# A change to a kernel

A Trainium2 kernel in raw Bass. Each change is traced through the code before it is run; then its result is given, and at the end why.

## The inputs

From the reference program:

~~~python
D_MODEL = 1024
BATCH = 1
SEQ = 512
DEPTH = 2
N_MIXERS = 2
N_A_LAYERS = (DEPTH + N_MIXERS - 1) // N_MIXERS
N_B_LAYERS = DEPTH // N_MIXERS
D_FF = 4 * D_MODEL
RMS_EPS = 1e-6
ROPE_THETA = 10000.0
N_MOD = 6
D_RNN = 1280
LRU_BLOCKS = 5
LRU_BLOCK = D_RNN // LRU_BLOCKS
CONV_WIDTH = 4
LRU_C = 8.0
N_HEADS = 16
HEAD_DIM = D_MODEL // N_HEADS
KV_DIM = HEAD_DIM
IDX_HEADS = 8
IDX_DIM = 64
TOPK_MAX = 256
Q_BLOCK = 128
B_WIDTHS = (N_HEADS * HEAD_DIM, KV_DIM, KV_DIM, IDX_HEADS * IDX_DIM, IDX_DIM, IDX_HEADS)
B_IN = sum(B_WIDTHS)
B_SPLITS = tuple(int(v) for v in np.cumsum(B_WIDTHS)[:-1])
GRID_W = 64
CTX_LEN = 256
NORM_EPS = 1e-6
GDN_HEADS = 8
GDN_DK = 64
GDN_DV = 64
GDN_CONV = 5
GDN_CHUNK = 64
GDN_QK_W = GDN_HEADS * GDN_DK
GDN_V_W = GDN_HEADS * GDN_DV
MLA_HEADS = 8
MLA_NOPE = 64
MLA_ROPE = 32
MLA_V = 64
MLA_Q_LORA = 256
MLA_KV_LORA = 128
NA_HEADS = 8
NA_DIM = 64
NA_WIN_H = 8
NA_WIN_W = 16
NA_W = NA_HEADS * NA_DIM
GQA_HEADS = 8
GQA_KV_HEADS = 2
def setup_inputs(seed=0):
    out = dict(first_inputs(seed))
    for name, value in second_inputs(seed + 1).items():
        if name != "x":
            out[name + "_2"] = value
    return out
def setup_inputs(seed=0):
    import zlib
    import numpy as np
    out = dict(_drawn_inputs(seed))
    spreads = {}
    factors = {'norm_mix_g': 3.137,
     'norm_ffn_g': 3.414,
     'a_conv_b': 3.861,
     'a_gate_r_b': 8.0,
     'a_gate_i_b': 8.0,
     'b_q_norm_g': 8.0,
     'b_k_norm_g': 8.0,
     'b_mod_2': 6.067,
     'g_pre_mix_2': 5.113,
     'g_post_mix_2': 7.026,
     'g_pre_ffn_2': 4.87,
     'g_post_ffn_2': 21.812,
     'gdn_a_log_2': 3.469,
     'gdn_out_norm_2': 8.0,
     'mla_q_norm_2': 8.0,
     'mla_w_q_up_2': 3.057,
     'mla_kv_norm_2': 8.0,
     'na_rpb_2': 64.0,
     'gqa_q_norm_2': 21.572,
     'gqa_k_norm_2': 8.0}
    for name, (base, spread) in spreads.items():
        noise = np.random.default_rng([zlib.crc32(name.encode()), seed]).standard_normal(out[name].shape)
        drawn = base * np.exp(spread * noise) if base else spread * noise
        out[name] = jnp.asarray(drawn.astype(out[name].dtype))
    for name, factor in factors.items():
        out[name] = (out[name] * factor).astype(out[name].dtype)
    return out
~~~

## The kernel

This version passes the check below. Parts that the changes do not touch are left out, as marked.

~~~python
from contextlib import ExitStack
import numpy as np
import concourse.bass as bass
from concourse import mybir
F32 = mybir.dt.float32
F32R = mybir.dt.float32r
ALU = mybir.AluOpType
ACT = mybir.ActivationFunctionType
AXX = mybir.AxisListType.X
S, C, ST = 512, 256, 768
NEG = -1.0e30
GONE = -3.0e38
PANEL = 32
NSLOT = 2
SBW = 53000
GROUP = 8
# ... lines 17 to 113 left out
    col = p % 64
# ... lines 115 to 121 left out
        row, cl = (t // 64).astype(np.float32), (t % 64).astype(np.float32)
# ... lines 123 to 137 left out
    def __init__(self, sem, step=1):
        self.sem, self.step, self.n, self.total, self.when = sem, step, 0, 0, {}
    def up(self, *events):
        self.n += self.step
        for ev in events:
            self.when[ev] = self.n
        return self.sem, self.step
    def now(self):
        return self.sem, self.n
class Stage:
    counting = True
    def __init__(self, sem, name):
        self.name = name
        self.pe, self.act, self.dve, self.pool = self.all = [Signal(sem(f"{name}_{x}"))
                                                             for x in ("pe", "act", "dve", "pool")]
    def at(self, *event):
        for s in self.all:
            if event in s.when:
                return s.sem, s.when[event]
        assert Stage.counting, (self.name, event)
        return self.pe.sem, 0
# ... lines 159 to 161 left out
    def __init__(self, e):
        self.e, self.had = e, {}
        self.load = e.dma_start
    def wait_ge(self, sem, value):
        if value > self.had.get(id(sem), 0):
            self.e.wait_ge(sem, value)
            self.had[id(sem)] = value
class TensorLane(Lane):
    def __init__(self, e):
        super().__init__(e)
        self.mm, self.tr = e.matmul, e.transpose
class ScalarLane(Lane):
    def __init__(self, e):
        super().__init__(e)
        self.act, self.tables = e.activation, e.preload_act_table_set
class GpsimdLane(Lane):
    def __init__(self, e):
        super().__init__(e)
        self.tt, self.ts, self.cp, self.memset = e.tensor_tensor, e.tensor_scalar, e.tensor_copy, e.memset
class VectorLane(GpsimdLane):
    def __init__(self, e):
        super().__init__(e)
        self.stt, self.rec, self.red = e.scalar_tensor_tensor, e.reciprocal, e.tensor_reduce
        self.ttr, self.max8, self.replace8, self.scan = e.tensor_tensor_reduce, e.max, e.match_replace, e.tensor_tensor_scan
# ... lines 186 to 191 left out
def col(x, w=128):
    return slice(x * w, (x + 1) * w)
def par(y):
    return slice(64 * y, 64 * y + 64)
# ... lines 196 to 234 left out
class Weights:
    def __init__(self, slots, sems):
        self.plan = weight_plan()
        self.slots, self.sems = slots, sems
        self.npanel = -(-len(self.plan) // PANEL)
        self.where = {t: i for i, t in enumerate(self.plan) if t is not None}
        self.final = {}
        for i, t in enumerate(self.plan):
            if t is not None:
                self.final[i // PANEL, t[0] in SPLIT] = i
        self.fetched = 0
# ... lines 246 to 251 left out
    def done(self, name, k, m, n=1):
        i = self.where[name, k, m] + n - 1
        return [("panel", i // PANEL)] if self.final[i // PANEL, name in SPLIT] == i else []
class Modulation:
    count = 0
    def __init__(self, st, jobs, alloc_tiles, d_ada, sems, early=()):
        self.st, self.jobs, self.d_ada, self.sems, self.early = st, jobs, d_ada, sems, early
        self.slots = alloc_tiles(2, 2048)
        self.products = alloc_tiles(1, 1024)[0] if any(len(j[1]) > 1 for j in jobs) else None
        self.base = Modulation.count - len(early) // 2
        Modulation.count += len(jobs) - len(early) // 2
# ... lines 263 to 268 left out
    def sp(self, e, at):
# ... lines 270 to 276 left out
    def dve(self, v, at, D):
# ... lines 278 to 282 left out
        _, conds, bias, MOD = self.jobs[j]
# ... lines 284 to 298 left out
def program(nc, d_w, d_ada, d_const, d_rope, d_par, d_cond, d_rpb, d_x, d_ctx, d_out):
    with ExitStack() as es:
        with nc.sbuf_tensor("SB", [128, SBW], F32) as SB:
            pass
        PSB = es.enter_context(nc.psum_tensor("PSB", [128, 8 * 512], F32))
        pos = [0]
        def sem(name):
            return es.enter_context(nc.semaphore(name))
        def alloc(n):
            a = SB[:, pos[0]:pos[0] + n]
            pos[0] += n
            assert pos[0] <= SBW, pos[0]
            return a
        def tiles(n, w):
            a = alloc(n * w)
            return [a[:, i * w:(i + 1) * w] for i in range(n)]
        cst, parm = alloc(NCONST), alloc(NPARAM)
        K = {n: cst[:, o:o + w] for n, (o, w) in CONSTS.items()}
        Pm = {n: parm[:, o:o + w] for n, (o, w) in PARAMS.items()}
        ident, ones = K["ident"], K["ones"]
        x0 = pos[0] = -(-pos[0] // 64) * 64
        X = tiles(8, S)
        xc0 = pos[0]
        XC = tiles(8, C)
        XREG = SB[:, x0:x0 + 8 * ST]
        spill = nc.dram_tensor("spill", [128, 8 * ST], F32, kind="Internal").ap()
        w0 = pos[0]
        wslot = tiles(NSLOT, PANEL * 128)
# ... lines 327 to 338 stand in the diff
        with nc.sbuf_tensor("below_ctx", [128, xc0], F32), nc.sbuf_tensor("XCR", [128, 8 * C], F32R) as XCR:
            pass
# ... lines 341 to 368 left out
        def rounded_tiles(name, n, w, at=None):
            if at is None:
                at = pos[0]
                alloc(n * w)
            assert at % 64 == 0
            with ExitStack() as below:
                if at > arena0:
                    below.enter_context(nc.sbuf_tensor(f"{name}_below", [128, at - arena0], F32))
                t = below.enter_context(nc.sbuf_tensor(name, [128, n * w], F32R))
            return [(t[:, i * w:(i + 1) * w].bitcast(F32), t[:, i * w:(i + 1) * w]) for i in range(n)]
        def stage(name, at=arena0):
# ... lines 380 to 388 left out
        LAT, BOTH = [(0, S)], [(0, S), (S, C)]
# ... lines 390 to 399 left out
        def modulation(st, jobs, early=()):
            return Modulation(st, jobs, tiles, d_ada, ada_landed, early)
        def mod_jobs(i, cs, first=0, end=12):
            m = len(cs)
            MOD = MOD1[:, 48 * i:48 * i + 48] if i < 2 else MOD2[:, 96 * (i - 2):96 * (i - 2) + 96]
# ... lines 405 to 407 left out
        def panels(e, name, k, m, ahead=NSLOT):
# ... lines 409 to 418 left out
        def linear(e, st, g0, ring, name, mts, nkt, xs, chunks, ready, m=128, each=None, free=0):
            g = g0
            for i, mt in enumerate(mts):
                if each:
                    each(i)
                for k in range(nkt):
                    t, landed = W.tile(name, k, mt)
                    e.wait_ge(*landed)
                    for c, (lo, n) in enumerate(chunks):
# ... lines 428 to 431 left out
                        done = [("mm", g + c)] if k == nkt - 1 else []
# ... lines 433 to 441 left out
            def __init__(self, st, tiles_, bufs):
                self.st, self.bufs = st, bufs
                self.first = W.where[tiles_[0]]
                self.of = {t: W.where[t] - self.first for t in tiles_}
                assert self.first % GROUP == 0
                self.groups = -(-len(tiles_) // GROUP)
# ... lines 448 to 456 left out
            def act(self, e, A, j):
                if j < self.groups:
                    p, t, (hf, hr, lr) = self.group(j)
                    e.wait_ge(*W.landed(p))
                    if j >= len(self.bufs):
                        e.wait_ge(*self.st.at("group_used", j - len(self.bufs)))
                    e.act(hr, t, ACT.Copy).then_inc(*A.up(("hi", j)))
# ... lines 464 to 494 left out
        def linear3(e, st, g0, ring, sp, name, mts, ks, xs, chunks, ready, each=None, free=0):
# ... lines 496 to 564 left out
        def inv_rms(e, A, r, lo, n, waits, key, count=1024.0):
# ... lines 566 to 578 left out
        def rglru(mod):
            st = stage("rglru")
            P, A, D, G = st.all
            H, SQ = tiles(8, S), tiles(2, S)
# ... lines 583 to 801 left out
        def add_square(v, D, st, acc, t, mt, lo=0, n=S):
# ... lines 803 to 827 left out
        def ffn1(i, mod):
            st = stage(f"ffn1_{i}")
            P, A, D, G = st.all
            H, HID = pairs(8, S), pairs(8, S)
            WS = AHEAD + rounded_tiles(f"ffn1_weights{i}", 1, GROUP * 128)
            T = banks[4:7]
            R, acc = tiles(2, S), alloc(ST)
            SQ = R
# ... lines 836 to 965 left out
            return sp, pe, act, dve, pool
        class QueryParts:
            def __init__(self, st, n, nqb, queries, slots, ready):
                self.st, self.n, self.nqb, self.queries, self.slots, self.ready = st, n, nqb, queries, slots, ready
            def act(self, e, A, h):
                if h < self.n:
# ... lines 972 to 979 stand in the diff
                    y, other = par(h % 2), par(1 - h % 2)
                    hi, *low = self.slots(h)
                    v.wait_ge(*self.st.at("q_hi", h))
                    if low:
                        v.cp(hi[1][other, :], hi[0][y, :]).then_inc(*D.up())
                        v.tt(low[0][1][y, :], self.queries(h)[y, :], hi[0][y, :], ALU.subtract).then_inc(*D.up(("q_lo", h)))
# ... lines 986 to 1014 stand in the diff
                        p, hh, b = self.items[s]
                        h, nk, ns = 2 * p + hh, self.nkeys(b), len(self.score_banks)
                        ps = self.score_banks[s % ns]
                        if s >= ns:
                            e.wait_ge(*st.at("score_read", s - ns))
                        for wq in self.q_ready(h):
                            e.wait_ge(*wq)
                        for lo in range(0, nk, 512):
                            n = min(512, nk - lo)
                            steps = self.passes(h, b, lo, n)
                            for x, (q, k) in enumerate(steps):
# ... lines 1026 to 1032 stand in the diff
                                e.wait_ge(*st.at("tbank", u - 2))
                            for j in range(0, n, 128):
# ... lines 1035 to 1075 stand in the diff
                        mx, m2, s1, s2, rc = self.scratch(s)
                        pb = self.SB_[s % 3]
                        n = self.mask(h, b)
                        e.wait_ge(*st.at("neg_max", s))
                        if s >= 3:
                            e.wait_ge(*st.at("p_read", s - 3))
                        if n is None:
                            e.act(pb[:, 0:nk], ps[:, 0:nk], ACT.Exp, bias=mx, accum_out=s1).then_inc(*A.up(("exp", s), ("score_read", s)))
                        else:
                            n = n[0]
# ... lines 1086 to 1108 stand in the diff
                        mx, m2, s1, s2, rc = self.scratch(s)
                        pb = self.SB_[s % 3]
                        n = self.mask(h, b)
                        v.wait_ge(*st.at("score", s))
# ... lines 1113 to 1119 stand in the diff
                            n, mask, ready = n
                            first = -3.0e38
                            if n < nk:
                                v.red(m2, ps[:, n:nk], AXX, ALU.max).then_inc(*D.up())
                                v.wait_ge(*D.now())
                                first = m2
                            for r in ready:
                                v.wait_ge(*r)
                            v.ttr(pb[:, 0:n], ps[:, 0:n], mask, 1.0, first, ALU.add, ALU.max, mx).then_inc(
# ... lines 1129 to 1154 stand in the diff
                self.SQ, self.RST = SQ, RST
                self.uses = [(i, c) for i in range(len(xs)) for c in range(len(chunks(i)))]
# ... lines 1157 to 1175 left out
            def act(self, e, A, i):
# ... lines 1177 to 1179 left out
                for c, (lo, n) in enumerate(self.chunks(i)):
                    b, _ = self.bank(i, c)
# ... lines 1182 to 1186 left out
            def dve(self, v, D, i):
                st, r = self.st, self.RST[i % len(self.RST)]
                for c, (lo, n) in enumerate(self.chunks(i)):
                    x = self.xs[i][:, lo:lo + n]
                    v.wait_ge(*st.at("head_rms", i, c))
                    v.stt(x, x, self.gain(i), r[:, lo:lo + n], ALU.mult, ALU.mult).then_inc(*D.up(("normed", i)))
        class Rotation:
            def __init__(self, st, bank, T, cos, sin, xs, ready):
                self.st, self.b, self.T, self.cos, self.sin, self.xs, self.ready = st, bank, T, cos, sin, xs, ready
# ... lines 1196 to 1201 left out
            def dve(self, v, D, i):
                st = self.st
                v.wait_ge(*st.at("turn", i))
                if i >= len(self.T):
                    v.wait_ge(*st.at("turned", i - len(self.T)))
                v.tt(self.T[i % len(self.T)], self.b, self.sin, ALU.mult).then_inc(*D.up(("turn_sin", i)))
            def act(self, e, A, i):
                st = self.st
                e.wait_ge(*st.at("turn", i))
                if i >= len(self.T):
                    e.wait_ge(*st.at("turned", i - len(self.T)))
                e.act(self.T[i % len(self.T)], self.b, ACT.Copy).then_inc(*A.up(("turn_sin", i)))
# ... lines 1214 to 1232 left out
        def squares_act(e, A, st, mt, x, acc, SQ, lo=0, n=S):
# ... lines 1234 to 1236 left out
        def dsa(mod):
            st = stage("dsa")
            P, A, D, G = st.all
            H, WS = pairs(8, S), [rounded_tiles(f"dsa_weights{j}", 1, GROUP * 128)[0] for j in range(4)]
            QT, QI, KK = tiles(8, S), tiles(4, S), alloc(S)
            (KH, KH_R), (KL, KL_R) = rounded_tiles("dsa_keys", 2, S)
            QP = [[t] for t in rounded_tiles("dsa_queries", 2, S)]
# ... lines 1244 to 1250 stand in the diff
            LT, KIZ, KI = tiles(3, S), tiles(2, S), alloc(S)
            gs, g8 = small(8), small(1)
            dst = QT + [KK] + QI + [KI]
            order = [13, 9, 10, 11, 12, 8] + list(range(8))
            hv = HalvesInPlace(st, [t for t in W.plan if t and t[0] in ("b_in", "b_out")], WS)
            hn = HeadNorm(st, lambda i: LAT, banks[6:7], 64.0, lambda i: g8 if i else Pm["kg"], [KK] + QT,
                          HQ, HR)
            rot = Rotation(st, banks[7], RT, RP[0], RP[1], [dst[t] for t in order],
# ... lines 1259 to 1274 stand in the diff
                for x in range(2):
                    e.load(RP[x], d_rope[:, x * S:(x + 1) * S]).then_inc(rope_landed, 16)
                for mt in order[:5] + [14] + order[5:]:
                    panels(e, "b_in", 7, mt)
                for mt in range(8):
                    panels(e, "b_out", 7, mt)
            def scores_pe(e, b):
                nk = 128 * (b + 1)
# ... lines 1283 to 1290 left out
            def pe(e):
# ... lines 1292 to 1322 left out
                def last_queries(i, u):
# ... lines 1324 to 1328 left out
                        e.wait_ge(*st.at("head_ln", 8, 0))
                    elif i == 4:
# ... lines 1331 to 1337 stand in the diff
                for j in range(2):
                    hv.act(e, A, j)
# ... lines 1340 to 1352 left out
                for s in range(9):
# ... lines 1354 to 1360 left out
                    if s < 3:
                        nk = 128 * (s + 2)
                        for h in range(8):
# ... lines 1364 to 1367 left out
                            e.act(LT[u % 3][:, 0:nk], banks[4 + u % 2][:, 0:nk], ACT.Relu, scale=0.125).then_inc(
                                *A.up(("index_relu", u)))
                    e.wait_ge(*st.at("mm", g))
                    e.act(dst[order[g]], banks[ring[g % 4]], ACT.Copy).then_inc(*A.up(("bank", g), ("evac", g)))
# ... lines 1372 to 1378 stand in the diff
                    if i < 4:
                        rot.act(e, A, 10 + i)
# ... lines 1381 to 1403 left out
            def dve(v):
# ... lines 1405 to 1414 left out
                for s in range(9):
                    if s >= 2:
                        hn.dve(v, D, s - 2)
                    if s < 3:
                        b, nk = s + 1, 128 * (s + 2)
                        v.wait_ge(*st.at("vw_scaled", b))
                        for h in range(8):
# ... lines 1422 to 1424 left out
                            if h == 0:
                                v.ts(SC[b], LT[u % 3][:, 0:nk], wcol, None, ALU.mult).then_inc(*D.up(("index_sum", u)))
                            else:
                                v.wait_ge(*D.now())
                                v.stt(SC[b], LT[u % 3][:, 0:nk], wcol, SC[b], ALU.mult, ALU.add).then_inc(
                                    *D.up(("index_sum", u)))
                        v.wait_ge(*D.now())
# ... lines 1432 to 1438 stand in the diff
                    return u
                att.dve(v, last_queries)
# ... lines 1441 to 1447 left out
            def pool(e):
# ... lines 1449 to 1471 left out
                for s in range(9):
                    if s == 3:
                        rot.pool(e, G, 5, True)
                        e.wait_ge(*st.at("turned", 5))
                        e.cp(KH_R, KK).then_inc(*G.up())
                        e.wait_ge(*G.now())
                        e.tt(KL_R, KK, KH, ALU.subtract).then_inc(*G.up(("key",)))
                    if s >= 5:
                        rot.pool(e, G, s + 1, True)
                    hv.pool(e, G, s + 9)
# ... lines 1482 to 1493 stand in the diff
        def pre2_dve(v, D, i, m, gname, s_sc, H, both, gl, gc):
# ... lines 1495 to 1519 left out
        class Post:
            def __init__(self, st, i, m, gname, s_gt, Y, acc, SQ, both, more, following=None):
                self.following = following
                self.st, self.i, self.m, self.gname, self.s_gt = st, i, m, gname, s_gt
                self.Y, self.acc, self.SQ, self.more, self.pbanks = Y, acc, SQ, more, banks[4:6]
                self.todo = [(0, S, X, 0), (S, C, XC, 1)][:2 if both else 1]
                self.gg = [small(8) for _ in self.todo]
# ... lines 1527 to 1574 left out
        def even(m):
            st = stage("even")
            P, A, D, G = st.all
            QKV, GT = tiles(12, ST), tiles(4, ST)
# ... lines 1579 to 1582 left out
            mark = pos[0]
# ... lines 1584 to 1911 left out
        def gdn(QKV, qkv0, GT, Ob, at):
            st = stage("gdn", at)
            P, A, D, G = st.all
            QT, KT, VT_ = QKV[0:4], QKV[4:8], QKV[8:12]
# ... lines 1916 to 1975 left out
            def free(e, *key):
# ... lines 1977 to 1983 left out
            def chunk_of(tile_, c):
                first = qkv0 + tile_ * ST
                return SB[:, first:first + 4 * ST].rearrange("p (x t) -> p x t", t=ST)[:, :, col(c)]
# ... lines 1987 to 1995 left out
            def sp(e):
# ... lines 1997 to 2033 left out
            def kk_pe(e, n, y):
                free(e, n, "kk", y)
                e.wait_ge(*st.at("key_beta", n))
                e.wait_ge(*st.at("key_rows", n, y))
                for x in range(4):
                    e.mm(bank(n, "kk", y)[:, col(x)], KZ[y][:, col(x)], kb(n)[:, col(x)]).then_inc(*P.up(("kk", n, y)))
# ... lines 2040 to 2046 stand in the diff
                def kk(n, y):
# ... lines 2048 to 2061 left out
                def out(b):
                    free(e, "out", b)
                    e.wait_ge(*st.at("o_normed", b))
                    for f in range(4):
                        e.tr(bank("out", b)[:, col(f)], O[b][:, col(f)], ident).then_inc(*P.up(("o_T", b)))
# ... lines 2067 to 2444 left out
            def dve(v):
                after(v, st)
                for mt in range(8):
                    for c, (lo, n) in enumerate(BOTH):
                        squares2_dve(v, D, st, mt, c, lo, n, acc, SQ)
                v.wait_ge(spill_landed, 32)
                post.dve(v, D)
# ... lines 2452 to 2456 left out
        def ffn2(i, m, both):
# ... lines 2458 to 2462 left out
            H, HID = pairs(8, wdt), pairs(4, wdt)
            WS = AHEAD + [rounded_tiles(f"ffn2_weights{i}_{j}", 1, GROUP * 128)[0] for j in range(1 if both else 2)]
            Y = tiles(8, wdt)
            T = tiles(3, S)
# ... lines 2467 to 2479 left out
            def pe(e):
# ... lines 2481 to 2484 left out
                for first, end in FF2:
                    u0 = u
# ... lines 2487 to 2529 left out
            def dve(v):
# ... lines 2531 to 2539 left out
                for first, end in FF2:
                    for mt in range(first, end):
                        for c, (lo, n) in enumerate(chunks):
# ... lines 2543 to 2549 left out
                            hf, _, lr = (a[:, lo:lo + n] for a in HID[mt - first])
# ... lines 2551 to 2572 left out
        def odd(m):
            st = stage("odd")
# ... lines 2575 to 2577 left out
            Y = [SB[:, pos[0] + i * ST:pos[0] + i * ST + S] for i in range(8)]
# ... lines 2579 to 2586 stand in the diff
            xs = GQ + GK
            hn = HeadNorm(st, lambda i: LAT if i < 4 else BOTH, banks[6:7], 64.0, lambda i: g8 if i < 4 else Pm["gkn"],
# ... lines 2589 to 2598 left out
            def sp(e):
# ... lines 2600 to 2637 left out
            def act(e):
                after(e, st)
                pre2_act(e, A, st, m, 0, H, True)
                for g, (mt, c, lo, n) in enumerate(groups):
# ... lines 2642 to 2647 left out
                    elif mt < 8:
                        for y in range(2):
                            e.act(NKP[2 * (mt - 4) + y][1][par(y), lo:lo + n], ps[par(y), :], ACT.Copy).then_inc(*A.up(("key_hi", g)))
                    else:
                        e.act(xs[mt - 8][:, lo:lo + n], ps, ACT.Copy).then_inc(*A.up(("bank", g)))
                        if g + 1 == len(groups) or groups[g + 1][0] != mt:
                            hn.act_square(e, A, mt - 8, lambda c_: st.at("bank", first[mt] + c_))
# ... lines 2655 to 2661 stand in the diff
                for b in range(6):
                    e.wait_ge(*st.at("values", 6 + b))
                    e.act(GV[b], banks[b][:, 0:128], ACT.Copy).then_inc(*A.up(("value_read", 6 + b)))
            def dve(v):
# ... lines 2666 to 2669 left out
                for g, (mt, c, lo, n) in enumerate(groups):
                    if 4 <= mt < 8:
                        ps = banks[ring[g % 6]][:, 0:n]
                        v.wait_ge(*st.at("key_hi", g))
                        for y in range(2):
                            f, r = NKP[2 * (mt - 4) + y]
                            v.tt(r[par(1 - y), lo:lo + n], ps[par(y), :], f[par(y), lo:lo + n], ALU.subtract).then_inc(
                                *D.up(("bank", g)))
                v.wait_ge(rope_landed, 32)
                for i in range(7):
                    if i < 6:
# ... lines 2681 to 2687 stand in the diff
                e.wait_ge(*st.at("h", 15))
                for y in range(2):
                    rows = par(1 - y)
                    e.ts(QP[2 * y + 1][1][rows, :].rearrange("p (x c) -> p x c", c=128),
                         ones[rows, :].unsqueeze(1).broadcast_to([64, 4, 128]), 0.0, None, ALU.mult).then_inc(
# ... lines 2693 to 2696 left out
                for x in range(2):
                    hi, low = GKP[2 * x], GKP[2 * x + 1]
                    e.wait_ge(*st.at("turned", 4 + x))
                    e.wait_ge(*st.at("normed", 4 + x))
# ... lines 2701 to 2712 stand in the diff
                q = [t[1][:, col(b)] for t in parts.slots(h)]
                if h < 8:
                    return [(x, NKP[h][1][:, l:l + n]) for x in q]
                return [(q[0], k[1][:, l:l + n]) for k in GKP[2 * ((h - 8) // 4):2 * ((h - 8) // 4) + 2]]
            att = Attention(st, 8, 4, passes,
                            lambda h, b, j: (NV[j][:, h * 64:h * 64 + 64] if h < 8 else
# ... lines 2719 to 2725 stand in the diff
                    if h >= 4:
                        e.wait_ge(*st.at("neg_max", 4 * (h - 4) + 3))
                    e.load(TB[h % 4], d_rpb[h, :, :]).then_inc(rpb_landed[h % 4], 16)
                panels(e, "o_out", 0, 0)
            def pe(e):
                after(e, st)
                att.pe(e)
            def act(e):
                after(e, st)
                att.act(e)
            def dve(v):
                after(v, st)
# ... lines 2738 to 2748 stand in the diff
            acc, SQ = alloc(S), tiles(2, S)
            ring = (0, 1, 2, 3, 4, 5)
            post = Post(st, 1, m, "gqm", 2, Y, acc, SQ, False, True, "ffn2_1")
            def sp(e):
# ... lines 2753 to 2759 left out
            def act(e):
                after(e, st)
                for mt in range(8):
                    e.wait_ge(*st.at("mm", mt))
                    e.act(Y[mt], banks[ring[mt % 6]], ACT.Copy).then_inc(*A.up(("bank", mt)))
                    e.wait_ge(*A.now())
                    squares2_act(e, A, st, mt, 0, 0, S, Y[mt], acc, SQ)
                post.act(e, A)
            def dve(v):
                after(v, st)
                for mt in range(8):
                    squares2_dve(v, D, st, mt, 0, 0, S, acc, SQ)
                post.dve(v, D)
# ... lines 2773 to 2775 left out
            return sp, pe, act, dve, pool
        m2 = [[(part(MOD2[:, 96 * i:96 * i + 96], s, 2, 0), part(MOD2[:, 96 * i:96 * i + 96], s, 2, 1))
               for s in range(6)] for i in range(2)]
        programs = [rglru(MOD1[:, 0:48]), ffn1(0, MOD1[:, 0:48]), dsa(MOD1[:, 48:96]), ffn1(1, MOD1[:, 48:96])]
        even_in, (QKV, GT, MIXb, RAW, AB, mark, spill_landed) = even(m2[0])
# ... lines 2781 to 2788 stand in the diff
                sp(e)
# ... lines 2790 to 2811 left out
        for st in stages:
# ... lines 2813 to 2816 left out
        def _(e):
            sync_program(Lane(e))
        @block.scalar
        def _(e):
            scalar_program(ScalarLane(e))
        @block.tensor
        def _(e):
            tensor_program(TensorLane(e))
        @block.vector
        def _(e):
            vector_program(VectorLane(e))
        @block.gpsimd
        def _(e):
# ... lines 2830 to 2835 left out
    up, kv = a["mla_w_q_up_2"][0], a["mla_w_kv_up_2"][0].reshape(128, 8, 128)
# ... lines 2837 to 2869 left out
def pack_params(a):
    def cols(v):
        return np.asarray(v).reshape(-1, 128).T
    def rows(v):
# ... lines 2874 to 2892 left out
        for col in range(64):
# ... lines 2894 to 2917 left out
~~~

## The check

Each version is built for the chip and then run in the instruction-level simulator with its race detector on. The run must end, and the outputs must be finite and agree with the reference within bounds. A version can fail by a data race, a semaphore race, a deadlock, NaN or inf, wrong values, a read of memory that it has not written, or a refusal by the build. The simulator fills memory that was never written with NaN and refuses most reads of bytes that still belong to an earlier tile. The race detector takes semaphore waits and drains, with what follows from them, as order. Queue order serves between TensorE's matmuls and transposes, except in the row-tile case below; on another engine it does not order a compute instruction's write after an earlier compute instruction's read, whatever the distance. It also counts as data races, when nothing orders them, two engines on one PSUM bank and 32-partition quadrant, reads included; two matmuls from different row tiles of one tiling mode into one bank and quadrant; and two Pool instructions in which different Q7 cores both read or both write the same 16 partitions, the cores being counted from each operand's start partition. A wait on an engine's compute instruction covers its earlier compute instructions. Most reads of SBUF or PSUM bytes last written under another tensor's name are refused, padding included.

## Change 1, to the kernel above

~~~diff
--- before.py
+++ after.py
@@ -327,12 +327,12 @@
         RX = alloc(ST)
         MOD1 = alloc(96)
         MOD2 = alloc(192)
-        SMALL = alloc(700)
+        SMALL = alloc(380)
         spos = [0]
         def small(n):
             a = SMALL[:, spos[0]:spos[0] + n]
             spos[0] += n
-            assert spos[0] <= 700
+            assert spos[0] <= 380
             return a
         banks = [PSB[:, i * 512:(i + 1) * 512] for i in range(8)]
         arena0 = pos[0] = -(-pos[0] // 64) * 64
@@ -972,8 +972,8 @@
                     y = par(h % 2)
                     for w in self.ready(h):
                         e.wait_ge(*w)
-                    if h >= 2:
-                        e.wait_ge(*self.st.at("score", self.nqb * (h - 1) - 1))
+                    if h >= 4:
+                        e.wait_ge(*self.st.at("score", 2 * self.nqb * (h // 2 - 1) - 1))
                     e.act(self.slots(h)[0][1][y, :], self.queries(h)[y, :], ACT.Copy).then_inc(*A.up(("q_hi", h)))
             def dve(self, v, D, h):
                 if h < self.n:
@@ -986,29 +986,34 @@
                     else:
                         v.tt(hi[1][other, :], self.queries(h)[y, :], hi[0][y, :], ALU.subtract).then_inc(*D.up(("q_lo", h)))
         class Attention:
-            def __init__(self, st, npairs, nqb, passes, V, nkeys, mask, out, q_ready, u0=0, parts=None, out_free=lambda p: []):
-                self.out_free = out_free
+            def __init__(self, st, npairs, nqb, passes, V, nkeys, mask, out, q_ready, u0=0, parts=None, rest=None):
                 self.st, self.npairs, self.nqb, self.passes, self.V, self.parts = st, npairs, nqb, passes, V, parts
-                self.nkeys, self.mask, self.out, self.q_ready = nkeys, mask, out, q_ready
+                self.nkeys, self.mask, self.out, self.q_ready, self.rest = nkeys, mask, out, q_ready, rest
                 self.u0 = u0
-                self.items = [(p, hh, b) for p in range(npairs) for hh in range(2) for b in range(nqb)]
+                self.items = [(p, hh, b) for p in range(npairs) for b in range(nqb) for hh in range(2)]
+                self.chunks = [(p, b0, min(nqb, b0 + 4)) for p in range(npairs) for b0 in range(0, nqb, 4)]
                 widest = max(nkeys(b) for b in range(nqb))
                 self.score_banks = [PSB[:, 0:1024], PSB[:, 1024:2048]] if widest > 512 else banks[0:4]
-                self.SB_, self.PT, self.ST_ = tiles(3, widest), tiles(2, widest), tiles(6, 8)
-                self.OV = tiles(2, 128 * nqb)
+                self.SB_, self.PT, self.ST_ = tiles(3, widest), tiles(4, widest), tiles(6, 8)
                 self.tbanks, self.obanks = banks[4:6], banks[6:8]
             def steps(self):
                 n = len(self.items)
-                for i in range(n + 5):
-                    p = (i - 4) // (2 * self.nqb) - 1 if i >= 5 and (i - 4) % (2 * self.nqb) == 0 else None
-                    yield i, i if i < n else None, i - 2 if 2 <= i <= n + 1 else None, i - 3 if 3 <= i <= n + 2 else None, p
+                for i in range(n + 4):
+                    pair = (i - 4) // 2 if i >= 4 and i % 2 == 0 and i - 4 < n else None
+                    done = None
+                    if i >= 5 and i % 2:
+                        p, _, b = self.items[i - 5]
+                        done = next((k for k, (cp, _, end) in enumerate(self.chunks) if cp == p and end == b + 1), None)
+                    yield i, i if i < n else None, i - 1 if 1 <= i <= n else None, i - 2 if 2 <= i <= n + 1 else None, pair, done
+            def chunk_of(self, p, b):
+                return next(k for k, (cp, b0, end) in enumerate(self.chunks) if cp == p and b0 <= b < end)
             def scratch(self, i):
                 sc = self.ST_[i % 6]
                 return [sc[:, j:j + 1] for j in range(5)]
             def pe(self, e, hook=None):
                 st, P = self.st, self.st.pe
                 u = self.u0
-                for i, s, t, w, p_out in self.steps():
+                for i, s, _, t, pair, _ in self.steps():
                     if hook:
                         u = hook(i, u)
                     if s is not None:
@@ -1026,7 +1031,7 @@
                                 e.mm(ps[:, lo:lo + n], q, k, x == 0, x == len(steps) - 1).then_inc(*P.up(("score", s)))
                     if t is not None:
                         nk = self.nkeys(self.items[t][2])
-                        e.wait_ge(*st.at("exp", t))
+                        e.wait_ge(*st.at("p_scaled", t))
                         for lo in range(0, nk, 512):
                             n = min(512, nk - lo)
                             if u >= 2:
@@ -1035,41 +1040,42 @@
                                 e.tr(self.tbanks[u % 2][:, j:j + 128], self.SB_[t % 3][:, lo + j:lo + j + 128], ident).then_inc(
                                     *P.up(("transposed", u), ("p_read", t)))
                             u += 1
-                    if w is not None:
-                        p, hh, b = self.items[w]
-                        h, nt = 2 * p + hh, self.nkeys(b) // 128
-                        e.wait_ge(*st.at("p_T", w))
-                        if w >= 2:
-                            e.wait_ge(*st.at("value_read", w - 2))
+                    if pair is not None:
+                        p, _, b = self.items[2 * pair]
+                        k, nt = self.chunk_of(p, b), self.nkeys(b) // 128
+                        if k >= 2:
+                            e.wait_ge(*st.at("attended", k - 2))
+                        for hh in range(2):
+                            e.wait_ge(*st.at("p_T", 2 * pair + hh))
+                        at = (b - self.chunks[k][1]) * 128
                         for j in range(nt):
-                            e.mm(self.obanks[w % 2][:, 0:64], self.PT[w % 2][:, col(j)], self.V(h, b, j), j == 0,
-                                 j == nt - 1).then_inc(*P.up(("value", w)))
-                    if p_out is not None:
-                        e.wait_ge(*st.at("value_read", 2 * self.nqb * (p_out + 1) - 1))
-                        for b0 in range(0, self.nqb, 4):
-                            if u >= 2:
-                                e.wait_ge(*st.at("tbank", u - 2))
-                            for b in range(min(4, self.nqb - b0)):
-                                e.tr(self.tbanks[u % 2][:, col(b)], self.OV[p_out % 2][:, col(b0 + b)], ident).then_inc(
-                                    *P.up(("transposed", u), ("out_read", p_out)))
-                            u += 1
+                            for hh in range(2):
+                                e.mm(self.obanks[k % 2][par(hh), at:at + 128], self.V(2 * p + hh, b, j),
+                                     self.PT[(2 * pair + hh) % 4][:, col(j)], j == 0, j == nt - 1).then_inc(*P.up(("value", pair)))
             def act(self, e, hook=None):
                 st, A = self.st, self.st.act
                 u = self.u0
-                for i, s, t, w, p_out in self.steps():
+                for i, s, _, t, _, done in self.steps():
                     if hook:
                         u = hook(i, u)
+                    if done is not None:
+                        p, b0, end = self.chunks[done]
+                        n = (end - b0) * 128
+                        e.wait_ge(*st.at("value", (p * self.nqb + end) - 1))
+                        ahead = [] if self.rest else [("attended", done)]
+                        e.act(self.out(p)[:, b0 * 128:b0 * 128 + n], self.obanks[done % 2][:, 0:n], ACT.Copy).then_inc(
+                            *A.up(("out_hi", done), *ahead))
                     if t is not None:
                         nk = self.nkeys(self.items[t][2])
                         for lo in range(0, nk, 512):
                             n = min(512, nk - lo)
                             e.wait_ge(*st.at("transposed", u))
-                            if t >= 2:
-                                e.wait_ge(*st.at("value", t - 2))
-                            e.act(self.PT[t % 2][:, lo:lo + n], self.tbanks[u % 2][:, 0:n], ACT.Copy).then_inc(*A.up(("tbank", u), ("p_T", t)))
+                            if t >= 4:
+                                e.wait_ge(*st.at("value", t // 2 - 2))
+                            e.act(self.PT[t % 4][:, lo:lo + n], self.tbanks[u % 2][:, 0:n], ACT.Copy).then_inc(*A.up(("tbank", u), ("p_T", t)))
                             u += 1
                     if self.parts and s is not None and s % self.nqb == 0:
-                        self.parts.act(e, A, s // self.nqb + 1)
+                        self.parts.act(e, A, s // self.nqb + 2)
                     if s is not None:
                         p, hh, b = self.items[s]
                         h, nk, ps = 2 * p + hh, self.nkeys(b), self.score_banks[s % len(self.score_banks)]
@@ -1086,23 +1092,14 @@
                             e.act(pb[:, 0:n], pb[:, 0:n], ACT.Exp, bias=mx, accum_out=s1).then_inc(*A.up(("exp", s)))
                             if n < nk:
                                 e.act(pb[:, n:nk], ps[:, n:nk], ACT.Exp, bias=mx, accum_out=s2).then_inc(*A.up(("exp", s), ("score_read", s)))
-                    if p_out is not None:
-                        for b0 in range(0, self.nqb, 4):
-                            nb = min(4, self.nqb - b0)
-                            e.wait_ge(*st.at("transposed", u))
-                            for w in self.out_free(p_out):
-                                e.wait_ge(*w)
-                            e.act(self.out(p_out)[:, b0 * 128:(b0 + nb) * 128], self.tbanks[u % 2][:, 0:nb * 128], ACT.Copy).then_inc(
-                                *A.up(("tbank", u), ("attended", p_out)))
-                            u += 1
             def dve(self, v, hook=None):
                 st, D = self.st, self.st.dve
                 u = self.u0
-                for i, s, t, w, p_out in self.steps():
+                for i, s, x, t, _, done in self.steps():
                     if hook:
                         u = hook(i, u)
                     if self.parts and s is not None and s % self.nqb == 2:
-                        self.parts.dve(v, D, s // self.nqb + 1)
+                        self.parts.dve(v, D, s // self.nqb + 2)
                     if s is not None:
                         p, hh, b = self.items[s]
                         h, nk, ps = 2 * p + hh, self.nkeys(b), self.score_banks[s % len(self.score_banks)]
@@ -1113,7 +1110,7 @@
                         if s >= 3:
                             v.wait_ge(*st.at("p_read", s - 3))
                         if s >= 6:
-                            v.wait_ge(*st.at("value_read", s - 6))
+                            v.wait_ge(*st.at("p_scaled", s - 6))
                         if n is None:
                             v.red(mx, ps[:, 0:nk], AXX, ALU.max, negate=True).then_inc(*D.up(("neg_max", s)))
                         else:
@@ -1129,26 +1126,26 @@
                                 *D.up(*([("score_read", s)] if n == nk else [])))
                             v.wait_ge(*D.now())
                             v.ts(mx, mx, -1.0, None, ALU.mult).then_inc(*D.up(("neg_max", s)))
-                    if t is not None:
-                        u += len(range(0, self.nkeys(self.items[t][2]), 512))
-                    if w is not None:
-                        p, hh, b = self.items[w]
+                    if done is not None and self.rest:
+                        p, b0, end = self.chunks[done]
+                        n = (end - b0) * 128
+                        v.wait_ge(*st.at("out_hi", done))
+                        v.tt(self.rest(p)[:, b0 * 128:b0 * 128 + n], self.obanks[done % 2][:, 0:n],
+                             self.out(p)[:, b0 * 128:b0 * 128 + n], ALU.subtract).then_inc(*D.up(("attended", done)))
+                    if x is not None:
+                        p, hh, b = self.items[x]
                         nk, masked = self.nkeys(b), self.mask(2 * p + hh, b)
-                        mx, m2, s1, s2, rc = self.scratch(w)
-                        v.wait_ge(*st.at("exp", w))
+                        mx, m2, s1, s2, rc = self.scratch(x)
+                        v.wait_ge(*st.at("exp", x))
                         if masked is not None and masked[0] < nk:
                             v.tt(s1, s1, s2, ALU.add).then_inc(*D.up())
                             v.wait_ge(*D.now())
                         v.rec(rc, s1).then_inc(*D.up())
                         v.wait_ge(*D.now())
-                        v.wait_ge(*st.at("value", w))
-                        if hh == b == 0 and p >= 2:
-                            v.wait_ge(*st.at("out_read", p - 2))
-                        at = b * 128 + hh * 64
-                        v.ts(self.OV[p % 2][:, at:at + 64], self.obanks[w % 2][:, 0:64], rc, None, ALU.mult).then_inc(
-                            *D.up(("value_read", w)))
-                    if p_out is not None:
-                        u += len(range(0, self.nqb, 4))
+                        pb = self.SB_[x % 3]
+                        v.ts(pb[:, 0:nk], pb[:, 0:nk], rc, None, ALU.mult).then_inc(*D.up(("p_scaled", x)))
+                    if t is not None:
+                        u += len(range(0, self.nkeys(self.items[t][2]), 512))
         class HeadNorm:
             def __init__(self, st, chunks, hbanks, count, gain, xs, SQ, RST):
                 self.st, self.chunks, self.hbanks, self.count, self.gain, self.xs = st, chunks, hbanks, count, gain, xs
@@ -1244,7 +1241,9 @@
             VW = tiles(4, 72)
             RP = tiles(2, S)
             MK = [alloc(128 * (b + 1)) for b in range(4)]
+            pos[0] = sc0 = -(-pos[0] // 64) * 64
             SC = [alloc(128 * (b + 1)) for b in range(4)]
+            QP += [[t] for t in rounded_tiles("dsa_queries_later", 2, S, sc0)]
             m8 = alloc(8)
             HQ, HR, RT = tiles(3, S), tiles(2, S), tiles(2, S)
             scratch = pos[0]
@@ -1259,16 +1258,15 @@
                            lambda i: st.at("evac", i) if i < 5 else st.at("normed", i - 5))
             rope_landed = sem("rope_landed")
             ring = (0, 1, 2, 3)
-            parts = QueryParts(st, 16, 4, lambda h: QT[h // 2], lambda h: QP[h % 2],
-                               lambda h: [st.at("turned", 6 + h // 2)])
+            parts = QueryParts(st, 16, 4, lambda h: QT[h // 2], lambda h: QP[h % 4],
+                               lambda h: [st.at("turned", 6 + h // 2)] + [st.at("mask", 3)] * (h in (2, 3)))
             pos[0] = scratch
             att = Attention(st, 8, 4,
-                            lambda h, b, lo, n: [(QP[h % 2][0][1][:, col(b)], k[:, lo:lo + n]) for k in (KH_R, KL_R)],
+                            lambda h, b, lo, n: [(QP[h % 4][0][1][:, col(b)], k[:, lo:lo + n]) for k in (KH_R, KL_R)],
                             lambda h, b, j: VW[j][:, 0:64],
                             lambda b: 128 * (b + 1),
                             lambda h, b: (128 * (b + 1), MK[b], [st.at("mask", b)]),
-                            lambda p: QI[p % 4], lambda h: [st.at("q_lo", h)], parts=parts,
-                            out_free=lambda p: [st.at("out", p - 4)] if p >= 4 else [])
+                            lambda p: H[p][1], lambda h: [st.at("q_lo", h)], parts=parts, rest=lambda p: H[p][2])
             acc, SQ = QT[0], QT[1:3]
             def sp(e):
                 after(e, st)
@@ -1331,7 +1329,7 @@
                         e.wait_ge(*st.at("turn_sin", 13))
                     return u
                 att.pe(e, last_queries)
-                linear3(e, st, 18, ring, hv, "b_out", range(8), range(8), H, LAT, lambda k, lo: [st.at("out", k)], free=18)
+                linear3(e, st, 18, ring, hv, "b_out", range(8), range(8), H, LAT, lambda k, lo: [st.at("attended", k)], free=18)
                 square_sums_pe(e, P, st, acc, SQ[1])
             def act(e):
                 after(e, st)
@@ -1372,7 +1370,8 @@
                     hn.act_square(e, A, s, lambda c: st.at("evac", g))
                     if s < 8:
                         hv.act(e, A, s + 10)
-                parts.act(e, A, 0)
+                for h in range(2):
+                    parts.act(e, A, h)
                 def last_queries(i, u):
                     if i < 2:
                         hn.act(e, A, 7 + i)
@@ -1432,7 +1431,8 @@
                         v.tt(SC[b][:, nk - 128:nk], SC[b][:, nk - 128:nk], K["causal"], ALU.add).then_inc(*D.up())
                     if 1 <= s < 7:
                         top_dve(v, 1 + (s - 1) // 2, 8 * ((s - 1) % 2))
-                parts.dve(v, D, 0)
+                for h in range(2):
+                    parts.dve(v, D, h)
                 def last_queries(i, u):
                     if 1 <= i < 3:
                         hn.dve(v, D, 6 + i)
@@ -1482,12 +1482,6 @@
                 for i in range(10, 14):
                     rot.pool(e, G, i, True)
                 hv.pool(e, G, 18)
-                for p in range(8):
-                    e.wait_ge(*st.at("attended", p))
-                    hf, hr, lr = H[p]
-                    e.cp(hr, QI[p % 4]).then_inc(*G.up())
-                    e.wait_ge(*G.now())
-                    e.tt(lr, QI[p % 4], hf, ALU.subtract).then_inc(*G.up(("out", p)))
                 for j in range(19, 23):
                     hv.pool(e, G, j)
             return sp, pe, act, dve, pool
@@ -2040,7 +2034,7 @@
             def front_pe(e, i):
                 if i == 48:
                     for y in range(2):
-                        e.wait_ge(*mst.at("score_read", 44 + y))
+                        e.wait_ge(*mst.at("score_read", 42 + y))
                         kk_pe(e, 0, y)
             def pe(e):
                 e.wait_ge(later_landed, 16)
@@ -2579,8 +2573,10 @@
             NKP, NV = rounded_tiles("neighbour_keys", 8, ST), tiles(6, 512)
             GQ, GKP, GV = tiles(4, S), rounded_tiles("odd_keys", 4, ST), tiles(6, 128)
             QP = [(XCR[:, i * S:(i + 1) * S].bitcast(F32), XCR[:, i * S:(i + 1) * S]) for i in range(4)]
+            QP += rounded_tiles("odd_queries", 4, S, arena0 + 8 * S)
+            OUT = [SB[:, arena0 + f * S:arena0 + (f + 1) * S] for f in range(8)]
             parts = QueryParts(st, 16, 4, lambda h: (NQ[h // 2] if h < 8 else GQ[h // 2 - 4]),
-                               lambda h: QP[2 * (h % 2):2 * (h % 2) + (2 if h < 8 else 1)], lambda h: [])
+                               lambda h: QP[2 * (h % 4):2 * (h % 4) + (2 if h < 8 else 1)], lambda h: [])
             mark = pos[0]
             RP, GK = tiles(2, S), tiles(2, ST)
             gl, gc, g8 = small(8), small(8), small(1)
@@ -2655,7 +2651,8 @@
                 hn.act(e, A, 4)
                 hn.act(e, A, 5)
                 e.wait_ge(*st.at("rests_zero", 1))
-                parts.act(e, A, 0)
+                for h in range(2):
+                    parts.act(e, A, h)
                 for b in range(6):
                     e.wait_ge(*st.at("values", b))
                     e.act(NV[b], banks[b], ACT.Copy).then_inc(*A.up(("value_read", b)))
@@ -2681,7 +2678,8 @@
                         hn.dve(v, D, i)
                     if i:
                         rot.dve(v, D, i - 1)
-                parts.dve(v, D, 0)
+                for h in range(2):
+                    parts.dve(v, D, h)
             def pool(e):
                 after(e, st)
                 e.wait_ge(rope_landed, 32)
@@ -2701,12 +2699,11 @@
                     e.cp(hi[1], GK[x]).then_inc(*G.up())
                     e.wait_ge(*G.now())
                     e.tt(low[1], GK[x], hi[0], ALU.subtract).then_inc(*G.up(("key", x)))
-            return (sp, pe, act, dve, pool), (H, parts, NKP, NV, GKP, GV, mark, Y)
-        def odd_attention(H, parts, NKP, NV, GKP, GV, mark):
+            return (sp, pe, act, dve, pool), (OUT, QP, parts, NKP, NV, GKP, GV, mark, Y)
+        def odd_attention(OUT, QP, parts, NKP, NV, GKP, GV, mark):
             st = stage("odd_att", mark)
             parts = QueryParts(st, parts.n, parts.nqb, parts.queries, parts.slots, parts.ready)
             P, A, D, G = st.all
-            OUT = [H[f][:, 0:S] for f in range(8)]
             TB = tiles(4, 896)
             rpb_landed = [sem(f"rpb_landed{i}") for i in range(4)]
             def passes(h, b, l, n):
@@ -2719,7 +2716,8 @@
                                              GV[j][:, ((h - 8) // 4) * 64:((h - 8) // 4) * 64 + 64]),
                             lambda b: ST,
                             lambda h, b: (512, TB[h % 4][:, (6 - 2 * b) * 64:(14 - 2 * b) * 64], [st.at("bias", h)]) if h < 8 else None,
-                            lambda p: OUT[p], lambda h: [st.at("q_lo", h)] if h else [], parts=parts)
+                            lambda p: OUT[p], lambda h: ([st.at("q_lo", h)] if h > 1 else []) + ([st.at("rests_zero", h - 2)] if h in (2, 3) else []),
+                            parts=parts)
             def sp(e):
                 after(e, st)
                 for h in range(8):
@@ -2738,11 +2736,17 @@
                 att.dve(v)
             def pool(e):
                 after(e, st)
+                for y in range(2):
+                    rows = par(1 - y)
+                    e.ts(QP[2 * y + 5][1][rows, :].rearrange("p (x c) -> p x c", c=128),
+                         ones[rows, :].unsqueeze(1).broadcast_to([64, 4, 128]), 0.0, None, ALU.mult).then_inc(
+                        *G.up(("rests_zero", y)))
+                    e.wait_ge(*G.now())
                 for h in range(8):
                     t3 = TB[h % 4].rearrange("p (e k) -> p e k", k=64)
                     e.wait_ge(rpb_landed[h % 4], 16 * (h // 4 + 1))
                     e.tt(t3, t3, K["namask"].unsqueeze(1).broadcast_to([128, 14, 64]), ALU.add).then_inc(*G.up(("bias", h)))
-            return (sp, pe, act, dve, pool), OUT
+            return sp, pe, act, dve, pool
         def odd_out(m, OUT, Y, mark):
             st = stage("o_out", mark)
             P, A, D, G = st.all
@@ -2781,8 +2785,8 @@
         low = mark - 6 * 32 - 4 * ST
         programs += [even_in, mla(QKV, GT, MIXb, RAW, AB, mark, spill_landed), gdn(QKV, arena0, GT, MIXb[:, 0:4 * ST], low),
                      even_out(m2[0], QKV, MIXb, low, spill_landed), ffn2(0, m2[0], True)]
-        odd_in, (H, parts, NKP, NV, GKP, GV, mark, Y) = odd(m2[1])
-        odd_att, OUT = odd_attention(H, parts, NKP, NV, GKP, GV, mark)
+        odd_in, (OUT, QP, parts, NKP, NV, GKP, GV, mark, Y) = odd(m2[1])
+        odd_att = odd_attention(OUT, QP, parts, NKP, NV, GKP, GV, mark)
         programs += [odd_in, odd_att, odd_out(m2[1], OUT, Y, mark), ffn2(1, m2[1], False)]
         def sync_program(e):
             for sp, _, _, _, _ in programs:
~~~

### Trace

1. Hunks in order.
 - SMALL shrinks from 700 to 380 columns, so arena0 moves.
 - QueryParts: the slot guard moves to h >= 4 and waits on `score` 2*nqb*(h//2-1)-1.
 - Attention: items go from (p, hh, b) to (p, b, hh). OV goes, and PT has four slots. Probabilities are scaled in SB_ (`p_scaled`). Value matmuls write transposed into obanks[k%2], one bank per chunk. `value_read` and `out_read` vanish, `out_hi` appears, and `attended` is counted per chunk.
 - dsa: two further query slots lie over SC. The output goes to H[p][1] and H[p][2], the Pool output loop goes, and linear3 waits on `attended`.
 - gdn: front_pe waits on score_read 42+y.
 - odd and odd_attention: four further QP slots at arena0+8*S, OUT at arena0, and a second zeroing of the rests on Pool.

2. Pipeline of Attention. At step i: PE scores i, transposes i-2, and at even i does pair (i-4)/2. DVE takes the maximum of i and scales i-1. ACT copies p_T of i-2, then does exp i.
 - Trip i=4: PE transposes item 2 after `p_scaled` 2 (DVE step 3), then pair 0 after p_T 0 and p_T 1 (ACT steps 2 and 3).
 - Trip i=20: pair 8 needs p_T 16 and 17 (ACT steps 18 and 19).
 - Last, n=32: i=34 does pair 15, and i=35 gives items[30] with b=3, whose chunk ends; ACT waits on `value` 15.
 Every wait points at an earlier step or at an earlier place in the same step, so no cycle appears.

3. Can a PT slot be overwritten early? ACT writes PT[t%4] after `value` t//2-2. For t=4 and 5 that is pair 0, the reader of slots 0 and 1. SB_[s%3] is rewritten after `p_read` s-3. Scratch s%6 is reused after `p_scaled` s-6, which itself followed `exp` s-6. All three hold.

4. Is the value matmul legal and correctly accumulated? V is [128 keys, 64] and PT is [128 keys, 128 queries], so the output is [64, 128] at partitions 0 or 64. The Trainium skill's PSUM page says a first matmul clears bits over the bank and the written quadrants, leaving data alone. The two heads use different quadrants, and finished columns of earlier b are not accumulated again. ACT reads after the chunk's last `value`, DVE reads after `out_hi`, and PE returns to the bank after `attended` k-2. No bank conflict there.

5. dsa banks 6 and 7 also serve HeadNorm and Rotation. The hook waits on `head_ln` 8 and, at i == 4, on `turn_sin` 13, and it runs ahead of pair 0 at i=4. Bank 7 is first used for chunk 1, later still.

6. dsa slots. SC holds 1280 columns; two tiles of 512 fit from sc0, which is aligned to 64. Heads 2 and 3 wait for `st.at("mask", 3)`. The DVE top-k calls run in the s loop, before the attention. ACT writes one half and DVE the other, so all 128 rows carry the new name before PE reads them. Which engine signals `mask` is left out. Head 4 reuses slot 0 after `score` 7, the last item of pair 0.

7. `v.tt(self.rest(p)..., self.obanks..., self.out(p)..., ALU.subtract)` has one PSUM input, which is legal, and one float32r input. The Trainium skill does not say how VectorE treats that type beyond a DMA reading it as float32; nothing printed refuses it. H is free by then, because `value` follows the projections on PE.

8. gdn: why 42? The mla call is left out. If context blocks have fewer keys, the last wide items in the new order are 42 and 43, where the old order had 44 and 45, which would fit the edit. With 48 items and two score regions, PE would already have waited for score_read 45. Nothing printed shows a fault here.

9. odd slots. Head 2 uses QP[4] and QP[5], head 3 uses QP[6] and QP[7]. The zeroing `QP[2 * y + 5][1][rows, :]` hits QP[5] rows 64-127 and QP[7] rows 0-63, exactly the halves that DVE does not write. PE waits for `rests_zero` h-2. The Pool instructions are separated by `e.wait_ge(*G.now())`. The allocation of H is left out; the old OUT suggests stride ST, in which case 4096+2048 = 8*768 fits exactly.

10. Which unchanged lines count items? In odd_attention the bias table is `TB[h % 4]`, and sp does:
 `if h >= 4: e.wait_ge(*st.at("neg_max", 4 * (h - 4) + 3))`
 `e.load(TB[h % 4], d_rpb[h, :, :])`
 Index 4*(h-4)+3 was the last item of head h-4 when items ran head by head. The diff leaves this line as it is.

11. By hand with the new order, pair 0: items 0..7 are (b0,h0), (b0,h1), (b1,h0), (b1,h1), (b2,h0), (b2,h1), (b3,h0), (b3,h1). Head 0 therefore ends at item 6.
 - h=4 loads TB[0] after neg_max 3. Items 4 and 6 still read TB[0] in `v.ttr(pb[:, 0:n], ps[:, 0:n], mask, ...)`, with mask `TB[h % 4][:, (6 - 2 * b) * 64:(14 - 2 * b) * 64]`.
 - h=5 waits for 7, and head 1 ends at 7: sound.
 - h=6 waits for 11, while head 2 (pair 1, items 8..15) ends at 14: items 12 and 14 are exposed.
 - h=7 waits for 15: sound.

12. Does anything else order the load of h=4 behind item 6? SP waits only on that DVE count and its own earlier loads, and the load's semaphore is waited on by Pool, not by DVE before item 4. DVE at items 4 and 6 waits for `bias` 0, long met. So the DMA write into TB[0] is unordered with those two reads. Pool's in-place `e.tt(t3, t3, ...)` for h=4 follows the landing and is unordered with them too. Head 0 could then be given head 4's bias, but the detector needs only the missing order.

13. Space: PT and OV balance in dsa; odd_att grows by 512 and gains 320 back from SMALL. The total cannot be formed, and neither can the number of small() columns.

14. Weighing: the stale count in sp leaves a DMA write and DVE reads of TB[0], and again of TB[2], unordered on every schedule. Wrong values would be a consequence, met later. The remaining doubts, the small() total and the float32r operand, are weaker. The forecast is a data race in the odd attention.

Verdict before the run: it fails with a data race (chance of passing: 4 in 100).

### Result

The version failed with a data race.

~~~text
RaceCondition: Single-core race (core 0)
READ(SB) without proper synchronization with prior op WRITE(SB) that updates rpb_landed0 to 32, but this READ only waited on rpb_landed0 >= 16. The prior op is SDMA packets on HWDGE queue of SP (qSPDynamicHW) engines 0,1,2,3,4,5,6,7,8,9,10,11,12,13,14,15 (#454 on engine 0).
Prior Instruction I-776 :  SP DMACopy wait:S[odd_att_dve]>=20 out=[dt.float32@SB_set+43776:[[53000, 128], [1, 896]]] in=[dt.float32@in_rpb_set+458752:[[896, 128], [1, 896]]] queue=qSPDynamicHW mode=Copy oob_is_err=True cce_op=AluOpType.bypass single_packet=False ant_dge_precooked=True  update:S[rpb_landed0]+=16
Current Instruction I-24340 : DVE TENSOR_TENSOR_REDUCE_ADD_MAX wait:S[odd_att_dve]>=24 out=[dt.float32@SB_set+48128:[[53000, 128], [1, 512]], dt.float32@SB_set+52768:[[53000, 128], [1, 1]]] in=[dt.float32@PSB_set:[[4096, 128], [1, 512]], dt.float32@SB_set+43904:[[53000, 128], [1, 512]], dt.float32@SB_set+52769:[[53000, 128], [1, 1]], 1] isa_opcode=174 verify=True op_name=TENSOR_TENSOR_REDUCE_ADD_MAX rd1_en=True subdim=0 shape=CustomDveShape.TTSS imm2=0.0 row=2 perf_max=0 stateful=False 
~~~

## Trying a fix

Steps 10 to 12: I-776 reloads TB[0] (43776) after `odd_att_dve` 20, the stale `neg_max` 3. I-24340 reads 43904, offset 128, hence b=2: item 4. The repair must name head h-4's last item, 8*((h-4)//2)+6+h%2, which mends TB[2] too.

~~~diff
--- before.py
+++ after.py
@@ -2723,5 +2723,5 @@
                 for h in range(8):
                     if h >= 4:
-                        e.wait_ge(*st.at("neg_max", 4 * (h - 4) + 3))
+                        e.wait_ge(*st.at("neg_max", 8 * ((h - 4) // 2) + 6 + h % 2))
                     e.load(TB[h % 4], d_rpb[h, :, :]).then_inc(rpb_landed[h % 4], 16)
                 panels(e, "o_out", 0, 0)
~~~

The loads of heads 4 to 7 now wait for `neg_max` 6, 7, 14 and 15, each counted after the last `v.ttr` of the head whose table is replaced. Their biases are first needed at items 16, 17, 24 and 25, so no cycle arises. The patch takes no space. What remains is a fault that the race hid, in the later heads, the overlaid `OUT` or the left-out lines of the output stage; the earlier stages likely ran cleanly. Chance of passing: 85 in 100.

The patched version passed the check.

The run confirms the new indices and, for the check, the rest of the change; it was not run on a chip. The patch cures the fault: each reload now follows the last `v.ttr` on its slot. Only the waits of h=4 and h=6 move, from 3 to 6 and from 11 to 14; 7 and 15 stay, so no order beyond the need is added and no part of the change is given up.

## Why change 1 failed

The rule that decides is in the code: a slot of `TB` may be reloaded only after its last reader, and `neg_max` of an item follows that item's `v.ttr`. Before the change head h-4 ended at item 4*(h-4)+3, so the DVE count covered all its reads.

A chip would be exposed: the Trainium skill's DMA page says semaphore waits happen on the issuing sequencer before dispatch, so after item 3 nothing holds the write back from items 4 and 6. Wrong values there are likely, not run.

The trace in hindsight. Steps 10 to 12 decided it.

Step 2 is false in "Last, n=32": `Attention(st, 8, 4, ...)` gives 8·4·2 = 64 items, so the last pair is 31 at i=66, and i=67 ends the chunk of items[62] after `value` 31.

Step 12 says that SP also waits on "its own earlier loads"; the printed `sp` loop has no such wait, only the DVE count, which leaves its conclusion unchanged.

Step 8 guessed at the left-out mla call, step 9 at H's stride.

The patched version keeps index 42, the float32r subtraction and the 380 columns, so the doubts of steps 7, 8 and 13 are settled for the check.

To carry over. When a change reorders a loop whose position numbers name events, recompute every wait that derives an event index from the old order, including those in unchanged lines of other engines, such as a DMA's guard on a reused slot.
